# A change to a kernel

A Trainium2 kernel in Tile. Each change is traced through the code before it is run; then its result is given, and at the end why.

## The inputs

From the reference program:

~~~python
D_MODEL = 1024
BATCH = 1
SEQ = 256
DEPTH = 2
CTX_LEN = 256
GRID_W = 64
MLA_HEADS = 8
QK_NOPE_DIM = 64
QK_ROPE_DIM = 32
QK_HEAD_DIM = QK_NOPE_DIM + QK_ROPE_DIM
V_HEAD_DIM = 64
Q_LORA_RANK = 256
KV_LORA_RANK = 128
MLA_OUT = MLA_HEADS * V_HEAD_DIM
CONV_DIM = 512
CONV_K = 3
IN_SPLITS = [Q_LORA_RANK,
             Q_LORA_RANK + KV_LORA_RANK,
             Q_LORA_RANK + KV_LORA_RANK + QK_ROPE_DIM,
             Q_LORA_RANK + KV_LORA_RANK + QK_ROPE_DIM + CONV_DIM,
             Q_LORA_RANK + KV_LORA_RANK + QK_ROPE_DIM + 2 * CONV_DIM]
D_IN = Q_LORA_RANK + KV_LORA_RANK + QK_ROPE_DIM + 3 * CONV_DIM
KV_COL_START = Q_LORA_RANK
KV_COL_END = Q_LORA_RANK + KV_LORA_RANK + QK_ROPE_DIM
MIX_WIDTH = MLA_OUT + CONV_DIM
D_FF = 2816
N_MOD = 9
ROPE_BASE = 10000.0
EPS = 1e-6
Q_BLOCK = 128
ATTN_SCALE = 1.0 / math.sqrt(QK_HEAD_DIM)
kernel_name = "hybrid_mla_shortconv_macaron_dit"
_drawn_inputs = setup_inputs
def setup_inputs(seed: int = 0) -> dict:
    key = jax.random.key(seed)
    ks = jax.random.split(key, 20)
    f32 = jnp.float32
    def dense(k, shape, fan_in, gain=1.0):
        return jax.random.normal(k, shape, f32) * (gain * fan_in ** -0.5)
    def gains(k, shape):
        return 1.0 + 0.05 * jax.random.normal(k, shape, f32)
    return {
        "x": jax.random.normal(ks[0], (BATCH, SEQ, D_MODEL), f32),
        "c": jax.random.normal(ks[1], (BATCH, D_MODEL), f32),
        "ctx": jax.random.normal(ks[2], (BATCH, CTX_LEN, D_MODEL), f32),
        "c_ctx": jax.random.normal(ks[3], (D_MODEL,), f32),
        "w_ada": dense(ks[4], (DEPTH, D_MODEL, N_MOD * D_MODEL), D_MODEL, 0.5),
        "b_ada": 0.01 * jax.random.normal(ks[5], (DEPTH, N_MOD * D_MODEL), f32),
        "norm_w": gains(ks[6], (DEPTH, 3, D_MODEL)),
        "w_ffn1_in": dense(ks[7], (DEPTH, D_MODEL, 2 * D_FF), D_MODEL),
        "w_ffn1_out": dense(ks[8], (DEPTH, D_FF, D_MODEL), D_FF),
        "w_ffn2_in": dense(ks[9], (DEPTH, D_MODEL, 2 * D_FF), D_MODEL),
        "w_ffn2_out": dense(ks[10], (DEPTH, D_FF, D_MODEL), D_FF),
        "w_in": dense(ks[11], (DEPTH, D_MODEL, D_IN), D_MODEL),
        "q_norm_w": gains(ks[12], (DEPTH, Q_LORA_RANK)),
        "kv_norm_w": gains(ks[13], (DEPTH, KV_LORA_RANK)),
        "w_uq": dense(ks[14], (DEPTH, Q_LORA_RANK, MLA_HEADS * QK_HEAD_DIM), Q_LORA_RANK),
        "w_ukv": dense(ks[15], (DEPTH, KV_LORA_RANK, MLA_HEADS * (QK_NOPE_DIM + V_HEAD_DIM)), KV_LORA_RANK),
        "conv_w": dense(ks[16], (DEPTH, CONV_K, CONV_DIM), CONV_K),
        "w_out": dense(ks[17], (DEPTH, MIX_WIDTH, D_MODEL), MIX_WIDTH),
        "final_norm_w": gains(ks[18], (D_MODEL,)),
    }
def setup_inputs(seed=0):
    import zlib
    import numpy as np
    out = dict(_drawn_inputs(seed))
    spreads = {}
    factors = {'ctx': 3.66, 'b_ada': 3.235, 'q_norm_w': 8.0, 'kv_norm_w': 8.0}
    for name, (base, spread) in spreads.items():
        noise = np.random.default_rng([zlib.crc32(name.encode()), seed]).standard_normal(out[name].shape)
        drawn = base * np.exp(spread * noise) if base else spread * noise
        out[name] = __import__('jax').numpy.asarray(drawn.astype(out[name].dtype))
    for name, factor in factors.items():
        out[name] = (out[name] * factor).astype(out[name].dtype)
    return out
~~~

## The kernel

This version passes the check below.

~~~python
import math
from contextlib import ExitStack, nullcontext
import numpy as np
import concourse.bass as bass
import concourse.tile as tile
from concourse import mybir
from concourse._compat import with_exitstack
from concourse.masks import make_identity
F32 = mybir.dt.float32
F32R = mybir.dt.float32r
AF = mybir.ActivationFunctionType
ALU = mybir.AluOpType
AX = mybir.AxisListType
PSUM = bass.MemoryType.PSUM
P = 128
D = 1024
NKT = D // P
T = 256
TT = 2 * T
DEPTH = 2
HEADS = 8
NOPE = 64
ROPE = 32
QKD = NOPE + ROPE
VD = 64
QR = 256
KVR = 128
CONV = 512
DFF = 2816
NPAIR = DFF // P
HALF = NPAIR // 2
NMOD = 9
EPS = 1e-6
GRID_W = 64
ROPE_BASE = 10000.0
WCH = 1024
BUFS = {"h": 8, "a1": 4, "a2": 4, "a3": 4, "g": 3, "kq": 4, "wraw": 3, "whi": 5, "wlo": 5}
TBUFS = {"tmp": 2, "pr": 4, "cv": 2, "qf": 2}
HID = ("a1", "a2", "a3")
FILL = (0.9, 1.6)
AHEAD = (28, 32)
SKEW = 3
SKEW_IN = 1
NMM = 4
BURST = (5.0, 4.0)
KEYS_AT = (0, 1)
TAIL = 3
POOLED = 4
LAG = 2
NAHEAD = 2
EARLY = 6
LEAD = 1
EARLY_AT = (1, 1, 2, 2, 3, 3)
NT1 = 3
PACE = (1.75, 1.0, 1.4, 0.9)
@with_exitstack
def tile_kernel(ctx: ExitStack, tc: tile.TileContext, xT, ctxT, cT, cR, w_ada, b_ada, norm_w,
                f1i, f1o, f2i, f2o, f2r, w_in, qn_w, kvn_w, w_uq, w_ukv, conv_w, w_out, fin_w,
                qtab, out):
    nc = tc.nc
    def pool(name, bufs, **kw):
        return ctx.enter_context(tc.tile_pool(name=name, bufs=bufs, **kw))
    const = pool("const", 1)
    xp = pool("xp", 1)
    sp = pool("sp", 4)
    wp = pool("wp", 2)
    tp = pool("tp", 2)
    small = pool("small", 2)
    psm = pool("psm", NMM, space=PSUM)
    psn = pool("psn", 8 - NMM, space=PSUM)
    def slot(tag, name, shape=(P, WCH), dtype=F32):
        return sp.tile(list(shape), dtype, tag=tag, name=name, bufs=BUFS[tag])
    def pair(tag, name):
        t = slot(tag, name, (P, 2, TT), F32R)
        return t[:, 0, :], t[:, 1, :]
    def row(tag, name):
        return tp.tile([P, TT], F32, tag=tag, name=name, bufs=TBUFS[tag])
    def f32(ap):
        return ap.bitcast(F32)
    urgent = []
    def load(dst, src):
        with tc.issue_after(urgent[-1].ins) if urgent else nullcontext():
            return nc.sync.dma_start(dst, src)
    ident = const.tile([P, P], F32, name="ident")
    make_identity(nc, ident)
    mean_col = {}
    for n in (D, QR, KVR):
        mean_col[n] = const.tile([P, 1], F32, name=f"mean{n}")
        nc.vector.memset(mean_col[n], 1.0 / n)
    mhalf = const.tile([P, 4], F32, name="mhalf")
    nc.vector.memset(mhalf, -0.5)
    sel = const.tile([P, 2], F32, name="sel")
    nc.vector.tensor_copy(sel, ident[:, 0:2])
    for j in range(1, 4):
        nc.vector.tensor_tensor(sel, sel, ident[:, 32 * j:32 * j + 2], ALU.add)
    c_sb = const.tile([P, NKT, 2], F32, name="c_sb")
    nc.sync.dma_start(c_sb, cT)
    sc_pad = slot("g", "sc_pad")[:, 0:NKT * 32].rearrange("p (k c) -> p k c", c=32)
    nc.gpsimd.memset(sc_pad, 0.0)
    nc.scalar.activation(sc_pad[:, :, 0:2], c_sb, AF.Silu)
    scb = const.tile([P, 2, D], F32, name="scb")
    nw = const.tile([P, DEPTH, 3, NKT], F32, name="nw")
    ba = const.tile([P, DEPTH, NMOD, NKT], F32, name="ba")
    qnw = const.tile([P, DEPTH, 2], F32, name="qnw")
    kvnw = const.tile([P, DEPTH], F32, name="kvnw")
    cw = const.tile([P, DEPTH, 4, 3], F32, name="cw")
    qtb = const.tile([P, TT], F32, name="qtb")
    Xall = xp.tile([P, NKT, TT], F32, name="X")
    X = [Xall[:, m, :] for m in range(NKT)]
    first = [[const.tile([P, 2], F32, name=f"first{m}_{ct}") for ct in range(NKT)] for m in range(2)]
    def ada_first(ct):
        bank = psn.tile([P, TT], F32, tag="psn", name="psa")
        ps = bank[:, 0:T].rearrange("p (m c) -> p m c", c=P)
        for m in range(2):
            wt = slot(HID[m], "waf")
            waf = load(wt, w_ada[0, m, ct])
            for kt in (0, 2, 4, 6, 1, 3, 5, 7):
                j = kt // 2
                nc.tensor.matmul(ps[32 * j:32 * j + 32, m, :], sc_pad[:, kt, :], wt[:, kt * P:(kt + 1) * P],
                                 start=(kt % 2 == 0), stop=(kt % 2 == 1), tile_position=(0, 32 * j))
        st = row("cv", "ast")[:, 0:T].rearrange("p (m c) -> p m c", c=P)
        nc.scalar.copy(st, ps)
        return waf, st, bank[:, T:T + 4].rearrange("p (m c) -> p m c", c=2)
    def ada_first_end(ct, st, pt):
        for m in range(2):
            nc.tensor.matmul(pt[:, m, :], st[:, m, :], sel, start=True, stop=True)
        nc.vector.tensor_scalar_add(first[0][ct], pt[:, 0, :], ba[:, 0, 0, ct:ct + 1])
        md = first[1][ct]
        nc.vector.tensor_scalar(md, pt[:, 1, :], ba[:, 0, 1, ct:ct + 1], 1.0, ALU.add, ALU.add)
        nc.vector.tensor_scalar_mul(md, md, nw[:, 0, 0, ct:ct + 1])
    mods = [[None if (d, m) < (0, 2) else const.tile([P, 2, NKT], F32, name=f"mod{d}_{m}")
             for m in range(NMOD)] for d in range(DEPTH)]
    def needed(d, m):
        return [1] if d == DEPTH - 1 and m >= 5 else [0, 1]
    def ada_chunk(d, m, ct):
        wt = slot("g", "wa")
        load(wt, w_ada[d, m, ct])
        md = mods[d][m]
        for s in needed(d, m):
            junk = slot("g", "junk")
            nc.vector.scalar_tensor_tensor(junk, wt, 1.0, scb[:, s, :], ALU.mult, ALU.mult,
                                           accum_out=md[:, s, ct:ct + 1])
        if ct == NKT - 1:
            for s in needed(d, m):
                nc.vector.tensor_tensor(md[:, s, :], md[:, s, :], ba[:, d, m, :], ALU.add)
                if m % 3 == 1:
                    nc.vector.scalar_tensor_tensor(md[:, s, :], md[:, s, :], 1.0, nw[:, d, m // 3, :],
                                                   ALU.add, ALU.mult)
                if m in (2, 8):
                    nc.vector.tensor_scalar_mul(md[:, s, :], md[:, s, :], 0.5)
    def mod(d, m, s, kt):
        return first[m][kt][:, s:s + 1] if (d, m) < (0, 2) else mods[d][m][:, s, kt:kt + 1]
    ada_queue = [(d, m, ct) for d in range(DEPTH) for m in range(NMOD) for ct in range(NKT) if (d, m) >= (0, 2)]
    ada_due = [0.0]
    def ada(n, after):
        ada_due[0] += n
        while ada_due[0] >= 1:
            ada_due[0] -= 1
            if ada_queue:
                with tc.issue_after(after.ins):
                    ada_chunk(*ada_queue.pop(0))
    def ada_until(d, m):
        while ada_queue and ada_queue[0][:2] <= (d, m):
            ada_chunk(*ada_queue.pop(0))
    turn, pooled = [0], [False]
    def wload(src, n, tags=("whi", "wlo"), by=None):
        raw = slot("wraw", "wraw")[:, :n]
        load(raw, src)
        if by is not None:
            nc.vector.tensor_tensor(raw, raw, by, ALU.mult)
        w = [slot(t, "w" + p, dtype=F32R)[:, :n] for t, p in zip(tags, ("hi", "lo"))]
        turn[0] += 1
        if not (pooled[0] and turn[0] % POOLED == 0):
            split(*w, raw)
            return w
        nc.scalar.copy(w[0], raw)
        for a in range(0, n, TT):
            c = slice(a, a + TT)
            nc.gpsimd.tensor_tensor(w[1][:, c], raw[:, c], f32(w[0][:, c]), ALU.subtract)
        return w
    last_mm = [None]
    def mm3(ps, w, x, start, stop):
        nc.tensor.matmul(ps, w[0], x[0], start=start, stop=False)
        nc.tensor.matmul(ps, w[0], x[1], start=False, stop=False)
        last_mm[0] = nc.tensor.matmul(ps, w[1], x[0], start=False, stop=stop)
        return last_mm[0]
    def split(hi, lo, src, eng=nc.vector):
        nc.scalar.copy(hi, src)
        return eng.tensor_tensor(lo, src, f32(hi), ALU.subtract)
    def rstd(sqs, n_mean, ncols, name):
        nt = ncols // P
        ss = psn.tile([P, 4], F32, tag="psn", name="psn_s")
        for t in range(nt):
            for i, sq in enumerate(sqs):
                nc.tensor.matmul(ss[:, t:t + 1], sq[:, t * P:(t + 1) * P], mean_col[n_mean],
                                 start=(i == 0), stop=(i == len(sqs) - 1))
        v = small.tile([P, 4], F32, tag="v", name="v")
        nc.vector.tensor_scalar_add(v[:, :nt], ss[:, :nt], EPS)
        r = small.tile([P, 4], F32, tag="r", name="r")
        nc.gpsimd.tensor_tensor(r[:, :nt], v[:, :nt], mhalf[:, :nt], ALU.pow)
        R = psn.tile([P, TT], F32, tag="psn", name="psn_r")
        for t in range(nt):
            nc.tensor.matmul(R[:, t * P:(t + 1) * P], r[:, t:t + 1].broadcast_to([P, P]), ident, start=True, stop=True)
        return R[:, :ncols]
    class Norm:
        def __init__(self, d, i, streams):
            self.d, self.i, self.streams = d, i, streams
            self.acc = {s: small.tile([P, T], F32, tag=f"acc{s}", name=f"acc{s}", bufs=1) for s in streams}
            self.sums = {s: [self.acc[s]] for s in streams}
            self.H = None
            self.AX = []
        def ahead(self, m, s):
            hi, lo = pair(("a3", "kq")[m % 2], "ax")
            split(hi[:, 0:4], lo[:, 0:4], mod(self.d, 3 * self.i, s, m).broadcast_to([P, 4]))
            a, x = mod(self.d, 3 * self.i + 1, s, m), X[m][:, s * T:(s + 1) * T]
            nc.scalar.activation(hi[:, 4:4 + T], x, AF.Copy, scale=a)
            nc.vector.scalar_tensor_tensor(lo[:, 4:4 + T], x, a, f32(hi[:, 4:4 + T]), ALU.mult, ALU.subtract)
            self.AX.append((hi, lo))
        def add(self, m, s):
            xs = X[m][:, s * T:(s + 1) * T]
            if m == 0:
                nc.scalar.activation(self.acc[s], xs, AF.Square)
                return
            sq = small.tile([P, T], F32, tag="sq", name="sq")
            nc.scalar.activation(sq, xs, AF.Square)
            if m == NKT - 1 and len(self.streams) == 1:
                self.sums[s].append(sq)
            else:
                nc.vector.tensor_tensor(self.acc[s], self.acc[s], sq, ALU.add)
        def finish(self, s):
            R = rstd(self.sums[s], D, T, "n")
            if self.AX:
                self.R = row("qf", "R")[:, :T]
                nc.scalar.copy(self.R, R)
            for kt in range(NKT):
                self.apply(s, R, kt)
        def apply(self, s, R, kt):
            d, i, cs = self.d, self.i, slice(s * T, (s + 1) * T)
            x = X[kt][:, cs]
            if self.H is None:
                self.H = [pair("h", "h") for _ in range(NKT)]
            hi, lo = (h[:, cs] for h in self.H[kt])
            t1 = small.tile([P, T], F32, tag="t1", name="t1", bufs=NT1)
            nc.vector.scalar_tensor_tensor(t1, x, mod(d, 3 * i + 1, s, kt), R, ALU.mult, ALU.mult)
            nc.scalar.activation(hi, t1, AF.Identity, bias=mod(d, 3 * i, s, kt))
            nc.vector.scalar_tensor_tensor(lo, t1, mod(d, 3 * i, s, kt), f32(hi), ALU.add, ALU.subtract)
    def spans(streams, apart):
        if apart:
            return [(s * T, (s + 1) * T) for s in streams]
        return [(streams[0] * T, (streams[-1] + 1) * T)]
    def product(ps, w, xs, c, first=True, last=True):
        for k, x in enumerate(xs):
            mm3(ps, [v[:, k * P:(k + 1) * P] for v in w], [v[:, c[0]:c[1]] for v in x],
                first and k == 0, last and k == len(xs) - 1)
    def mmtile(c):
        return psm.tile([P, TT], F32, tag="mm", name="mm")[:, :c[1] - c[0]]
    def into_x(d, gate, streams, src, xs, nxt, pace=0):
        n = len(xs)
        held = {}
        if nxt is not None and nxt.d < DEPTH and len(streams) == 1:
            ada_until(nxt.d, 3 * nxt.i + 1)
        def block(b):
            i = b // NKT
            if i not in held:
                held[i] = wload(src(i), WCH)
            return [v[:, b % NKT * P:(b % NKT + 1) * P] for v in held[i]]
        for ms in (range(0, NKT - SKEW), range(NKT - SKEW, NKT)):
            apart = nxt is not None and ms.stop == NKT
            if apart and nxt.d < DEPTH:
                ada_until(nxt.d, 3 * nxt.i + 1)
            for c in spans(streams, apart):
                for m in ms:
                    pt = mmtile(c)
                    for k in range(n):
                        mm3(pt, block(m * n + k), [v[:, c[0]:c[1]] for v in xs[k]], k == 0, k == n - 1)
                    for s in streams:
                        if c[0] <= s * T < c[1]:
                            xm = X[m][:, s * T:(s + 1) * T]
                            end = nc.vector.scalar_tensor_tensor(xm, pt[:, s * T - c[0]:(s + 1) * T - c[0]],
                                                                 mod(d, gate, s, m), xm, ALU.mult, ALU.add)
                            if nxt is not None:
                                nxt.add(m, s)
                                if nxt.d < DEPTH and len(streams) == 1:
                                    nxt.ahead(m, s)
                    if not apart:
                        ada(0.7 * pace, end)
                if apart:
                    nxt.finish(c[0] // T)
    def gated(d, wi, j, nrm, streams):
        H = nrm.H
        done = [early.pop(0) for _ in range(2)] if early else None
        if not done:
            w = [wload(wi[d, j, gu], WCH) for gu in range(2)]
        hid = pair(HID[j % HALF % 3], "hid")
        if nrm.AX and j < NAHEAD:
            ps = [psn.tile([P, TT], F32, tag="psn", name="psf") if j == 0 else mmtile((0, TT)) for _ in range(2)]
            wb = small.tile([P, 2], F32, tag="wb", name="wb")
            f = []
            for gu in range(2):
                product(ps[gu][:, 0:T + 4], w[gu], nrm.AX, (0, T + 4))
                nc.scalar.copy(wb[:, gu:gu + 1], ps[gu][:, 0:1])
                f.append(row("pr", "f")[:, 0:T])
                nc.vector.tensor_tensor(f[gu], ps[gu][:, 4:4 + T], nrm.R, ALU.mult)
            nc.scalar.activation(f[0], f[0], AF.Silu, bias=wb[:, 0:1])
            nc.vector.scalar_tensor_tensor(f[1], f[1], wb[:, 1:2], f[0], ALU.add, ALU.mult)
            return hid, split(*[x[:, T:TT] for x in hid], f[1])
        for c in spans(streams, j < SKEW_IN and not done):
            ps = done or [mmtile(c) for _ in range(2)]
            if not done:
                for gu in range(2):
                    product(ps[gu], w[gu], H, c)
            sg = row("pr", "sg")[:, :c[1] - c[0]]
            nc.scalar.activation(sg, ps[0], AF.Silu)
            nc.vector.tensor_tensor(sg, sg, ps[1], ALU.mult)
            end = split(*[x[:, c[0]:c[1]] for x in hid], sg)
        return hid, end
    def ffn(d, wi, wo, gate, nrm, streams, nxt, pace):
        for half in range(2):
            hid = []
            for jj in range(HALF):
                x, end = gated(d, wi, half * HALF + jj, nrm, streams)
                hid.append(x)
                ada(pace, end)
            ada_until(d, gate)
            into_x(d, gate, streams, lambda i: wo[d, half, i], hid, nxt if half else None, pace)
    def ffn_end(d, wi, wr, gate, nrm):
        ada_until(d, gate)
        parts = [(tt, h) for tt in range(2) for h in range(2)]
        gb = slot("g", "gb")
        fwb = slot("g", "fwb")
        load(fwb, fin_w.broadcast_to([P, D]))
        xt, acc = {}, {}
        def spread(h, after):
            ps = mmtile((0, TT))
            for k in range(4):
                with tc.issue_after(after.ins):
                    nc.tensor.matmul(ps[:, k * P:(k + 1) * P], mod(d, gate, 1, 4 * h + k).broadcast_to([P, P]), ident,
                                     start=True, stop=True)
            nc.scalar.copy(gb[:, h * TT:(h + 1) * TT], ps)
        def turn_x(part, tag, after):
            tt, h = part
            ps = mmtile((0, TT))
            for k in range(4):
                with tc.issue_after(after.ins):
                    nc.tensor.transpose(ps[:, k * P:(k + 1) * P], X[4 * h + k][:, T + tt * P:T + (tt + 1) * P], ident)
            xt[part] = row(tag, "xt")
            nc.scalar.copy(xt[part], ps)
        def gather(part, k, x, w):
            tt, h = part
            ps = acc[part]
            cs, fs = slice(T + tt * P, T + (tt + 1) * P), slice(h * TT, (h + 1) * TT)
            end = mm3(ps, [v[:, cs] for v in x], [v[:, fs] for v in w], k == 0, k == NPAIR - 1)
            if k == 0 and part == parts[-1]:
                for i in range(4):
                    nc.tensor.matmul(ps[:, i * P:(i + 1) * P], X[4 * h + i][:, cs], ident, start=False, stop=False)
            return end
        hid, w = {}, {}
        for j in range(NPAIR):
            hid[j], end = gated(d, wi, j, nrm, [1])
            if j == 1:
                for h in range(2):
                    spread(h, last_mm[0])
            if j == 2:
                for part in parts:
                    acc[part] = psn.tile([P, TT], F32, tag="psn", name="pse")
            if 6 <= j < 9:
                turn_x(parts[j - 6], ("cv", "cv", "qf")[j - 6], last_mm[0])
            k = j - LAG
            if 0 <= j - 1:
                w[j - 1] = wload(wr[j - 1], WCH, by=gb)
            if 0 <= k < NPAIR - TAIL:
                for part in parts:
                    gather(part, k, hid[k], w[k])
        w[NPAIR - 1] = wload(wr[NPAIR - 1], WCH, by=gb)
        ms = small.tile([P, 4], F32, tag="ms", name="ms", bufs=1)
        z = {}
        for i, part in enumerate(parts):
            tt, h = part
            if i == 0:
                for p in parts[:2]:
                    for k in range(NPAIR - TAIL, NPAIR - 1):
                        gather(p, k, hid[k], w[k])
            with tc.issue_after(end.ins) if tt else nullcontext():
                for k in range(NPAIR - 1 if tt == 0 else NPAIR - TAIL, NPAIR):
                    end = gather(part, k, hid[k], w[k])
            x = acc[part]
            if part in xt:
                x = xt[part]
                nc.vector.tensor_tensor(x, acc[part], x, ALU.add)
            nc.scalar.activation(row("pr", "sqz"), x, AF.Square, scale=1.0 / math.sqrt(D), accum_out=ms[:, i:i + 1])
            z[h] = row("pr", "z") if part not in xt else x
            nc.vector.tensor_tensor(z[h], x, fwb[:, h * TT:(h + 1) * TT], ALU.mult)
            if h == 0:
                nc.vector.tensor_scalar_add(ms[:, i:i + 1], ms[:, i:i + 1], EPS)
                continue
            v = small.tile([P, 4], F32, tag="v", name="v")
            nc.vector.tensor_tensor(v[:, 0:1], ms[:, i:i + 1], ms[:, i - 1:i], ALU.add)
            r = small.tile([P, 4], F32, tag="r", name="r")
            nc.gpsimd.tensor_tensor(r[:, 0:1], v[:, 0:1], mhalf[:, 0:1], ALU.pow)
            nc.scalar.activation(z[0], z[0], AF.Copy, scale=r[:, 0:1])
            nc.vector.tensor_scalar_mul(z[1], z[1], r[:, 0:1])
            for hh, eng in ((0, nc.scalar), (1, nc.sync)):
                eng.dma_start(out[tt * P:(tt + 1) * P, hh * TT:(hh + 1) * TT], z[hh])
    def mixer(d, H, last, nxt):
        pooled[0] = True
        qs = [1] if last else [0, 1]
        q0 = qs[0] * T
        nq = len(qs) * T
        def proj(t):
            w = wload(w_in[d, t], WCH)
            pt = mmtile((q0, TT))
            product(pt, w, H, (q0, TT))
            return pt
        ckv = row("tmp", "ckv")
        sq = row("pr", "sqk")
        K = [pair("kq", "k") for _ in range(2)]
        w = [wload(w_in[d, t], WCH) for t in range(2)]
        for c in spans([0, 1], True):
            cs = slice(*c)
            ps = mmtile(c)
            product(ps, w[0], H, c)
            nc.scalar.copy(ckv[:, cs], ps)
            nc.scalar.activation(sq[:, cs], ckv[:, cs], AF.Square)
            ps = mmtile(c)
            product(ps, w[1], H, c)
            k1 = small.tile([P, T], F32, tag="t1", name="k1", bufs=NT1)
            k2 = small.tile([P, T], F32, tag="t1", name="k2", bufs=NT1)
            nc.vector.scalar_tensor_tensor(k1[64:96], ps[96:128], math.sqrt(QKD), qtb[96:128, cs], ALU.mult, ALU.mult)
            nc.vector.scalar_tensor_tensor(k2[64:96], ps[64:96], math.sqrt(QKD), qtb[64:96, cs], ALU.mult, ALU.mult)
            nc.vector.tensor_tensor(k2[64:96], k2[64:96], k1[64:96], ALU.add)
            split(K[0][0][64:96, cs], K[0][1][64:96, cs], k2[64:96])
        for k, r in ((K[0], 96), (K[1], 64), (K[1], 96)):
            for part, src in zip(k, K[0]):
                nc.sync.dma_start(f32(part[r:r + ROPE]), f32(src[64:96]))
        R = rstd([sq], KVR, TT, "kv")
        nc.vector.scalar_tensor_tensor(ckv, ckv, kvnw[:, d:d + 1], R, ALU.mult, ALU.mult)
        ckvn = pair("g", "ckvn")
        split(*ckvn, ckv)
        cq, sqq = [], []
        for i in range(2):
            ps = proj(2 + i)
            c = row("qf", "cq")[:, :nq]
            nc.scalar.copy(c, ps)
            cq.append(c)
            sq = row("pr", "sqq")[:, :nq]
            nc.scalar.activation(sq, c, AF.Square)
            sqq.append(sq)
        R = rstd(sqq, QR, nq, "q")
        cqn = []
        for i in range(2):
            nc.vector.scalar_tensor_tensor(cq[i], cq[i], qnw[:, d, i:i + 1], R, ALU.mult, ALU.mult)
            c = [x[:, :nq] for x in pair("g", "cqn")]
            split(*c, cq[i])
            cqn.append(c)
        MIX = [None] * 8
        def proj_steps(t):
            w = wload(w_in[d, t], WCH)
            pt = mmtile((q0, TT))
            for k in range(NKT):
                after = yield
                with tc.issue_after(after.ins) if after else nullcontext():
                    mm3(pt, [v[:, k * P:(k + 1) * P] for v in w], [v[:, q0:] for v in H[k]], k == 0, k == NKT - 1)
            return pt
        def conv(c):
            pg = yield from proj_steps(4 + 3 * c)
            g = row("cv", "g")[:, :nq]
            nc.scalar.copy(g, pg)
            px = yield from proj_steps(5 + 3 * c)
            nc.vector.tensor_tensor(g, g, px, ALU.mult)
            u = g.rearrange("p (s t) -> p s t", t=T)
            y = row("cv", "y")[:, :nq]
            yv = y.rearrange("p (s t) -> p s t", t=T)
            nc.scalar.activation(y, g, AF.Copy, scale=cw[:, d, c, 1:2])
            nc.vector.scalar_tensor_tensor(yv[:, :, 1:T], u[:, :, 0:T - 1], cw[:, d, c, 0:1], yv[:, :, 1:T],
                                           ALU.mult, ALU.add)
            nc.vector.scalar_tensor_tensor(yv[:, :, 0:T - 1], u[:, :, 1:T], cw[:, d, c, 2:3], yv[:, :, 0:T - 1],
                                           ALU.mult, ALU.add)
            pb = yield from proj_steps(6 + 3 * c)
            nc.vector.tensor_tensor(y, y, pb, ALU.mult)
            MIX[4 + c] = pair("a2", "mixc")
            split(*[x[:, q0:] for x in MIX[4 + c]], y)
        def convs():
            for c in range(4):
                yield from conv(c)
        steps = convs()
        for _ in range(1 + AHEAD[last]):
            next(steps)
        wv = wload(w_ukv[d, :, 512:1024], 512)
        vs = [slot(tag, "v", (P, 2, TT)) for tag in ("whi", "wlo")]
        V = [vs[tt // 2][:, tt % 2, :] for tt in range(4)]
        for tt in range(4):
            ps = psn.tile([P, TT], F32, tag="psn", name="psv")
            mm3(ps, [c[:, tt * P:(tt + 1) * P] for c in ckvn], wv, True, True)
            nc.scalar.copy(V[tt], ps)
        raw = slot("wraw", "wkraw")[:, 0:512]
        load(raw, w_ukv[d, :, 0:512])
        wk = pair("wraw", "wk")
        split(*wk, raw)
        def keys(t):
            ps = psn.tile([P, TT], F32, tag="psn", name="psk")
            mm3(ps, [w[:, t * P:(t + 1) * P] for w in wk], ckvn, True, True)
            return ps
        def keys_to(e, ps):
            split(K[e][0][0:NOPE], K[e][1][0:NOPE], ps[e * NOPE:(e + 1) * NOPE, :])
        def queries(h):
            raw = wp.tile([P, T], F32, tag="qraw", name="qraw")
            load(raw, w_uq[d, h])
            w = [wp.tile([P, T], F32R, tag=f"q{x}", name=f"wq{x}") for x in ("hi", "lo")]
            split(*w, raw)
            ps = psn.tile([P, TT], F32, tag="psn", name="psq")[:, :nq]
            for i in range(2):
                mm3(ps, [x[:, i * P:(i + 1) * P] for x in w], cqn[i], i == 0, i == 1)
            qf = row("qf", "qf")[:, :nq]
            nc.vector.tensor_tensor(qf, ps, qtb[:, q0:], ALU.mult)
            q = [x[:, :nq] for x in pair("kq", "q")]
            split(*q, qf)
            return q
        due = [BURST[last]]
        def filler(after):
            due[0] += FILL[last]
            while due[0] >= 1:
                due[0] -= 1
                try:
                    steps.send(after)
                except StopIteration:
                    due[0] = -1e9
        def scores(h, s, q):
            nk = TT if s else T
            probs = []
            for qt in range(2):
                qc = s * T - q0 + qt * P
                ps = psn.tile([P, TT], F32, tag="psn", name="pss")[:, :nk]
                filler(mm3(ps, [x[:, qc:qc + P] for x in q], [x[:, :nk] for x in K[h % 2]], True, True))
                nm = small.tile([P, 2], F32, tag="nm", name="nm", bufs=6)
                nc.vector.tensor_reduce(nm[:, 0:1], ps, op=ALU.max, axis=AX.X, negate=True)
                pr = row("pr", "pr")[:, :nk]
                nc.scalar.activation(pr, ps, AF.Exp, bias=nm[:, 0:1], accum_out=nm[:, 1:2])
                rc = small.tile([P, 1], F32, tag="rc", name="rc", bufs=6)
                nc.vector.reciprocal(rc, nm[:, 1:2])
                nc.vector.tensor_scalar_mul(pr, pr, rc)
                probs.append(pr)
            return probs
        def turned(s, probs):
            nk = TT if s else T
            pT = slot("a3", "pT", (P, 4, T))[:, :nk // P, :]
            for qt, pr in enumerate(probs):
                pt = psn.tile([P, TT], F32, tag="psn", name="pst")[:, :nk]
                for kt in range(nk // P):
                    end = nc.tensor.transpose(pt[:, kt * P:(kt + 1) * P], pr[:, kt * P:(kt + 1) * P], ident)
                filler(end)
                to = pT[:, :, qt * P:(qt + 1) * P]
                nc.scalar.copy(to, pt.rearrange("p (k t) -> p k t", t=P))
            return pT
        def attend(h, s, pT):
            t = h // 2
            nkt = 4 if s else 2
            ps = psn.tile([P, TT], F32, tag="psn", name="pso")[:, :T]
            for kt in range(nkt):
                r0 = kt % 2 * VD
                end = nc.tensor.matmul(ps[r0:r0 + VD, :], V[kt][:, h * VD:(h + 1) * VD], pT[:, kt, :],
                                       start=kt < 2, stop=kt >= nkt - 2, tile_position=(0, r0))
            filler(end)
            r = slice(h % 2 * VD, (h % 2 + 1) * VD)
            o = small.tile([P, T], F32, tag="t1", name="o1", bufs=NT1)[r]
            nc.scalar.copy(o, ps[VD:P])
            f = small.tile([P, T], F32, tag="sq", name="o2")[r]
            nc.vector.tensor_tensor(f, ps[0:VD], o, ALU.add)
            cs = slice(s * T, (s + 1) * T)
            if MIX[t] is None:
                MIX[t] = pair("a1", "mixa")
            split(MIX[t][0][r, cs], MIX[t][1][r, cs], f, nc.gpsimd)
        units = [(h, s) for h in range(HEADS) for s in qs]
        st1, st2 = {}, {}
        q = {0: queries(0)}
        for i in range(len(units) + 2):
            if i < len(units):
                h, s = units[i]
                if i == 0:
                    ps = keys(0)
                    keys_to(0, ps)
                    keys_to(1, ps)
                if s == KEYS_AT[last] and h % 2 and h + 1 < HEADS:
                    ps = keys(h // 2 + 1)
                    keys_to(0, ps)
                if s == qs[-1] and h + 1 < HEADS:
                    q[h + 1] = queries(h + 1)
                st1[i] = scores(h, s, q[h])
                if s == qs[-1] and h % 2 and h + 1 < HEADS:
                    keys_to(1, ps)
            if i >= 1 and i - 1 < len(units):
                st2[i - 1] = turned(units[i - 1][1], st1.pop(i - 1))
            if i >= 2:
                attend(*units[i - 2], st2.pop(i - 2))
        for _ in steps:
            pass
        pooled[0] = False
        ada_until(d, 5)
        order = (4, 5, 6, 7, 0, 1, 2, 3)
        into_x(d, 5, qs, lambda i: w_out[d, i], [MIX[k] for k in order], nxt)
    ends = {}
    for ct in range(LEAD):
        waf, *ends[ct] = ada_first(ct)
    nc.sync.dma_start(nw, norm_w)
    nc.sync.dma_start(ba, b_ada)
    for s, src in ((0, ctxT), (1, xT)):
        for a in (0, 4):
            nc.sync.dma_start(Xall[:, a:a + 4, s * T:(s + 1) * T],
                              src[a * P:(a + 4) * P, :].rearrange("(k p) t -> p k t", p=P))
    sums = [row("pr", "sums") for _ in range(2)]
    for s in range(2):
        for i in range(2):
            sq = slot("kq", "sq0", (P, 4, T))
            nc.scalar.activation(sq, Xall[:, 4 * i:4 * i + 4, s * T:(s + 1) * T], AF.Square)
            nc.vector.reduce_sum(sums[i][:, s * T:(s + 1) * T], sq.rearrange("p m t -> p t m"), axis=AX.X)
    R0 = row("tmp", "R0")
    nc.scalar.copy(R0, rstd(sums, D, TT, "n"))
    nrm = Norm(0, 0, [0, 1])
    early, at, we = [], [], []
    for ct in range(NKT + 1):
        while len(we) < EARLY and ct >= EARLY_AT[len(we)]:
            e = len(we)
            we.append(wload(f1i[0, e // 2, e % 2], WCH, ("whi", "wlo") if e < 4 else ("kq", "kq")))
        if ct < NKT and ct not in ends:
            waf, *ends[ct] = ada_first(ct)
        if ct >= 1:
            kt = ct - 1
            ada_first_end(kt, *ends[kt])
            for s in range(2):
                nrm.apply(s, R0[:, s * T:(s + 1) * T], kt)
            for e, w in enumerate(we):
                if e == len(early):
                    early.append((psm if e < 4 else psn).tile([P, TT], F32, tag="mm" if e < 4 else "psn", name="mme"))
                    at.append(0)
                for k in range(at[e], ct):
                    mm3(early[e], [v[:, k * P:(k + 1) * P] for v in w], nrm.H[k], k == 0, k == NKT - 1)
                at[e] = ct
    urgent.append(waf)
    for t, src in ((qnw, qn_w), (kvnw, kvn_w), (cw, conv_w), (qtb, qtab)):
        load(t, src)
    for s in range(2):
        load(scb[:, s, :], cR[s:s + 1, :].broadcast_to([P, D]))
    nc.scalar.activation(scb, scb, AF.Silu)
    for d in range(DEPTH):
        last = d == DEPTH - 1
        prev, nrm = nrm, Norm(d, 1, [0, 1])
        ffn(d, f1i, f1o, 2, prev, [0, 1], nrm, PACE[2 * d])
        qs = [1] if last else [0, 1]
        H, nrm = nrm.H, Norm(d, 2, qs)
        mixer(d, H, last, nrm)
        prev, nrm = nrm, None if last else Norm(d + 1, 0, qs)
        if last:
            ffn_end(d, f2i, f2r, 8, prev)
        else:
            ffn(d, f2i, f2o, 8, prev, qs, nrm, PACE[2 * d + 1])
def _tables():
    f = np.float32
    t = np.arange(T)
    inv = f(ROPE_BASE) ** (-np.arange(0, ROPE // 2, 2, dtype=f) / f(ROPE // 2))
    ar = (t // GRID_W).astype(f)[:, None] * inv
    ac = (t % GRID_W).astype(f)[:, None] * inv
    cos = np.concatenate([np.cos(ar), np.cos(ar), np.cos(ac), np.cos(ac)], 1).T
    sin = np.concatenate([-np.sin(ar), np.sin(ar), -np.sin(ac), np.sin(ac)], 1).T
    one, none = np.ones((ROPE, T), f), np.zeros((ROPE, T), f)
    cos, sin = np.concatenate([one, cos], 1), np.concatenate([none, sin], 1)
    q = np.concatenate([np.ones((NOPE, TT), f), cos, sin]) * f(1.0 / math.sqrt(QKD))
    return q.astype(f)
def _layout(i):
    i = {k: np.asarray(v) for k, v in i.items()}
    a = {}
    a["xT"] = i["x"][0].T
    a["ctxT"] = i["ctx"][0].T
    a["cT"] = np.stack([i["c_ctx"], i["c"][0]], -1).reshape(NKT, P, 2).transpose(1, 0, 2)
    a["cR"] = np.stack([i["c_ctx"], i["c"][0]])
    w = i["w_ada"].reshape(DEPTH, D, NMOD, NKT, P).transpose(0, 2, 3, 4, 1)
    f = w[0, 0:2].reshape(2, NKT, P, NKT, P).transpose(0, 1, 4, 3, 2).reshape(2, NKT, P, D)
    a["w_ada"] = np.concatenate([np.concatenate([f, w[0, 2:]])[None], w[1:]])
    a["b_ada"] = i["b_ada"].reshape(DEPTH, NMOD, NKT, P).transpose(3, 0, 1, 2)
    a["norm_w"] = i["norm_w"].reshape(DEPTH, 3, NKT, P).transpose(3, 0, 1, 2)
    for n in ("1", "2"):
        a[f"f{n}i"] = i[f"w_ffn{n}_in"].reshape(DEPTH, NKT, P, 2, NPAIR, P).transpose(0, 4, 3, 2, 1, 5).reshape(
            DEPTH, NPAIR, 2, P, D)
        m = DEPTH if n == "1" else DEPTH - 1
        o = i[f"w_ffn{n}_out"][:m].reshape(m, 2, HALF, P, NKT, P).transpose(0, 1, 4, 2, 3, 5)
        a[f"f{n}o"] = o.reshape(m, 2, HALF, NKT, P, P).transpose(0, 1, 2, 4, 3, 5).reshape(m, 2, HALF, P, D)
    a["f2r"] = i["w_ffn2_out"][DEPTH - 1].reshape(NPAIR, P, D)
    w = i["w_in"]
    q, kv = QR, QR + KVR
    pe, b = kv + ROPE, kv + ROPE
    swap = np.concatenate([np.arange(8, 16), np.arange(8), np.arange(24, 32), np.arange(16, 24)])
    wpe = w[:, :, kv:pe]
    tiles = [w[:, :, q:kv],
             np.concatenate([np.zeros((DEPTH, D, 64), w.dtype), wpe, wpe[:, :, swap]], -1),
             w[:, :, 0:P], w[:, :, P:QR]]
    for c in range(4):
        for o in (CONV, 2 * CONV, 0):
            tiles.append(w[:, :, b + o + c * P:b + o + (c + 1) * P])
    a["w_in"] = np.stack([t.reshape(DEPTH, NKT, P, P).transpose(0, 2, 1, 3).reshape(DEPTH, P, D) for t in tiles], 1)
    a["qn_w"] = i["q_norm_w"].reshape(DEPTH, 2, P).transpose(2, 0, 1)
    a["kvn_w"] = i["kv_norm_w"].T
    u = i["w_uq"].reshape(DEPTH, QR, HEADS, QKD)
    u = np.concatenate([u, u[..., NOPE:][..., swap]], -1)
    a["w_uq"] = u.reshape(DEPTH, 2, P, HEADS, P).transpose(0, 3, 2, 1, 4).reshape(DEPTH, HEADS, P, 2 * P)
    k = i["w_ukv"].reshape(DEPTH, P, HEADS, 2, 64)
    a["w_ukv"] = k.transpose(0, 1, 3, 2, 4).reshape(DEPTH, P, 1024)
    a["conv_w"] = i["conv_w"].reshape(DEPTH, 3, 4, P).transpose(3, 0, 2, 1)
    o = i["w_out"].reshape(DEPTH, 2, 4, P, NKT, P)[:, ::-1]
    a["w_out"] = o.transpose(0, 4, 3, 1, 2, 5).reshape(DEPTH, NKT, P, D)
    a["fin_w"] = i["final_norm_w"].reshape(1, D)
    a["qtab"] = _tables()
    return {k: np.ascontiguousarray(v) for k, v in a.items()}
def kernel(**inputs):
    import concourse.bacc as _bacc
    import concourse.tile as _tile
    from concourse.bass_utils import run_bass_kernel_spmd as _run
    nc = _bacc.Bacc("TRN2", target_bir_lowering=False, num_devices=1, dynamic_dma_scratch_size=1024)
    arrays, args = {}, {}
    for name, a in _layout(inputs).items():
        arrays[f"in_{name}"] = a
        args[name] = nc.dram_tensor(f"in_{name}", a.shape, mybir.dt.from_np(a.dtype), kind="ExternalInput").ap()
    o = nc.dram_tensor("out_0", (T, D), F32, kind="ExternalOutput").ap()
    with _tile.TileContext(nc, schedule_with_timeline_sim=True) as tc:
        tile_kernel(tc, out=o, **args)
    r = _run(nc, [arrays], core_ids=[0])
    return np.ascontiguousarray(r.results[0]["out_0"]).reshape(1, T, D)
~~~

## The check

Each version is built for the chip and then run in the instruction-level simulator with its race detector on. The run must end, and the outputs must be finite and agree with the reference within bounds. A version can fail by a data race, a semaphore race, a deadlock, NaN or inf, wrong values, a read of memory that it has not written, or a refusal by the build. The simulator fills memory that was never written with NaN and refuses most reads of bytes that still belong to an earlier tile. Tile gives a tile its slot at its first write; tiles of one tag take their slots in the order in which the code first writes them, while other ready work may be reordered; a deadlock over slots is found when the kernel is built. The race detector takes semaphore waits and drains, with what follows from them, as order. Queue order serves between TensorE's matmuls and transposes, except in the row-tile case below; on another engine it does not order a compute instruction's write after an earlier compute instruction's read, whatever the distance. It also counts as data races, when nothing orders them, two engines on one PSUM bank and 32-partition quadrant, reads included; two matmuls from different row tiles of one tiling mode into one bank and quadrant; and two Pool instructions in which different Q7 cores both read or both write the same 16 partitions, the cores being counted from each operand's start partition. A wait on an engine's compute instruction covers its earlier compute instructions. Most reads of SBUF or PSUM bytes last written under another tensor's name are refused, padding included.

## Change 1, to the kernel above

~~~diff
--- before.py
+++ after.py
@@ -34,7 +34,7 @@
 GRID_W = 64
 ROPE_BASE = 10000.0
 WCH = 1024
-BUFS = {"h": 8, "a1": 4, "a2": 4, "a3": 4, "g": 3, "kq": 4, "wraw": 3, "whi": 5, "wlo": 5}
+BUFS = {"h": 1, "a1": 4, "a2": 4, "a3": 4, "g": 3, "kq": 4, "wraw": 3, "whi": 5, "wlo": 5}
 TBUFS = {"tmp": 2, "pr": 4, "cv": 2, "qf": 2}
 HID = ("a1", "a2", "a3")
 FILL = (0.9, 1.6)
@@ -52,7 +52,9 @@
 LEAD = 1
 EARLY_AT = (1, 1, 2, 2, 3, 3)
 NT1 = 3
-PACE = (1.75, 1.0, 1.4, 0.9)
+PACE = ((0.95, 1.8), (0.9, 1.6), (1.1, 2.0))
+FAST_FROM = 4
+FAST_STEP = 2
 @with_exitstack
 def tile_kernel(ctx: ExitStack, tc: tile.TileContext, xT, ctxT, cT, cR, w_ada, b_ada, norm_w,
                 f1i, f1o, f2i, f2o, f2r, w_in, qn_w, kvn_w, w_uq, w_ukv, conv_w, w_out, fin_w,
@@ -238,7 +240,8 @@
             d, i, cs = self.d, self.i, slice(s * T, (s + 1) * T)
             x = X[kt][:, cs]
             if self.H is None:
-                self.H = [pair("h", "h") for _ in range(NKT)]
+                self.all = slot("h", "h", (P, NKT, 2, TT), F32R)
+                self.H = [(self.all[:, k, 0, :], self.all[:, k, 1, :]) for k in range(NKT)]
             hi, lo = (h[:, cs] for h in self.H[kt])
             t1 = small.tile([P, T], F32, tag="t1", name="t1", bufs=NT1)
             nc.vector.scalar_tensor_tensor(t1, x, mod(d, 3 * i + 1, s, kt), R, ALU.mult, ALU.mult)
@@ -254,7 +257,7 @@
                 first and k == 0, last and k == len(xs) - 1)
     def mmtile(c):
         return psm.tile([P, TT], F32, tag="mm", name="mm")[:, :c[1] - c[0]]
-    def into_x(d, gate, streams, src, xs, nxt, pace=0):
+    def into_x(d, gate, streams, src, xs, nxt, pace=(0, 0)):
         n = len(xs)
         held = {}
         if nxt is not None and nxt.d < DEPTH and len(streams) == 1:
@@ -283,7 +286,7 @@
                                 if nxt.d < DEPTH and len(streams) == 1:
                                     nxt.ahead(m, s)
                     if not apart:
-                        ada(0.7 * pace, end)
+                        ada(pace[1], end)
                 if apart:
                     nxt.finish(c[0] // T)
     def gated(d, wi, j, nrm, streams):
@@ -314,13 +317,100 @@
             nc.vector.tensor_tensor(sg, sg, ps[1], ALU.mult)
             end = split(*[x[:, c[0]:c[1]] for x in hid], sg)
         return hid, end
+    def moving_sums(H):
+        out = [[] for _ in range(4)]
+        tags = iter(("kq", "kq", "kq", "kq", "kq", "cv", "qf", "tmp"))
+        def put(i, x):
+            tag = next(tags)
+            hi, lo = pair("kq", "ts") if tag == "kq" else [
+                tp.tile([P, TT], F32R, tag=tag, name="ts", bufs=TBUFS[tag]) for _ in range(2)]
+            split(hi, lo, x)
+            out[i] += [(hi[:, k * T:(k + 1) * T], lo[:, k * T:(k + 1) * T]) for k in range(2)]
+        def sub(to, a, b, op=ALU.subtract):
+            nc.vector.tensor_tensor(to.rearrange("p (k t) -> p k t", t=T), a, b, op)
+        for p in range(2):
+            def h(i, s, part):
+                return f32(H[:, 4 * i + 2 * p:4 * i + 2 * p + 2, part, s * T:(s + 1) * T])
+            def v(x):
+                return x.rearrange("p (k t) -> p k t", t=T)
+            x, y = row("pr", "tx"), row("pr", "ty")
+            sub(x, h(0, 1, 0), h(0, 0, 0))
+            sub(y, h(0, 1, 1), h(0, 0, 1))
+            sub(x, v(x), v(y), ALU.add)
+            put(0, x)
+            x2 = row("pr", "tx")
+            sub(x2, h(1, 1, 0), v(x))
+            sub(x2, v(x2), h(1, 1, 1), ALU.add)
+            put(1, x2)
+            x, y = row("pr", "tx"), row("pr", "ty")
+            sub(x, h(1, 1, 0), h(0, 1, 0))
+            sub(y, h(1, 1, 1), h(0, 1, 1))
+            sub(x, v(x), v(y), ALU.add)
+            put(2, x)
+            x = row("pr", "tx")
+            sub(x, h(1, 0, 0), v(x2))
+            sub(x, v(x), h(1, 0, 1), ALU.add)
+            put(3, x)
+        return out
+    def gated_fast(d, wi, j, H, sums):
+        g, u = (slot("wraw", "wraw") for _ in range(2))
+        load(g, wi[d, j, 0])
+        load(u, wi[d, j, 1])
+        a, b = slice(0, TT), slice(TT, WCH)
+        def parts(src):
+            n = src.shape[-1]
+            w = [slot(t, "w" + p, dtype=F32R)[:, :n] for t, p in (("whi", "hi"), ("wlo", "lo"))]
+            split(*w, src)
+            return w
+        wg = parts(g)
+        w22 = parts(u[:, b])
+        nc.vector.tensor_tensor(g[:, a], g[:, a], u[:, a], ALU.subtract)
+        nc.vector.tensor_tensor(u[:, a], u[:, a], u[:, b], ALU.add)
+        nc.vector.tensor_tensor(u[:, b], u[:, b], g[:, a], ALU.subtract)
+        s12 = parts(u)
+        nc.vector.tensor_tensor(g[:, b], g[:, b], u[:, b], ALU.subtract)
+        s34 = parts(g)
+        h = [[[(x[0][:, s * T:(s + 1) * T], x[1][:, s * T:(s + 1) * T]) for x in H[4 * i:4 * i + 4]] for s in range(2)]
+             for i in range(2)]
+        def times(ps, w, half, xs, start):
+            for k in range(4):
+                c = half * TT + k * P
+                mm3(ps, [v[:, c:c + P] for v in w], xs[k], start and k == 0, k == 3)
+        A, B = (mmtile((0, T)) for _ in range(2))
+        C = psn.tile([P, TT], F32, tag="psn", name="psg")[:, :T]
+        p, q, c = (row("pr", n) for n in ("pg", "qg", "sg"))
+        l, r = slice(0, T), slice(T, TT)
+        hid = pair(HID[j % HALF % 3], "hid")
+        times(A, wg, 0, h[0][0], True)
+        nc.scalar.copy(p[:, l], A)
+        times(C, wg, 1, h[1][0], True)
+        nc.vector.tensor_tensor(c[:, l], C, p[:, l], ALU.add)
+        times(A, s12, 1, sums[1], False)
+        nc.scalar.copy(q[:, l], A)
+        times(B, s12, 0, sums[0], True)
+        nc.scalar.copy(p[:, r], B)
+        times(A, s34, 0, sums[2], False)
+        nc.vector.tensor_tensor(q[:, r], A, p[:, r], ALU.add)
+        times(B, s34, 1, h[1][1], False)
+        nc.vector.tensor_tensor(c[:, r], B, q[:, l], ALU.add)
+        nc.scalar.activation(c, c, AF.Silu)
+        times(A, w22, 0, sums[3], False)
+        nc.vector.tensor_tensor(c[:, r], c[:, r], q[:, r], ALU.mult)
+        nc.vector.tensor_tensor(c[:, l], c[:, l], A, ALU.mult)
+        return hid, split(*hid, c)
     def ffn(d, wi, wo, gate, nrm, streams, nxt, pace):
         for half in range(2):
             hid = []
             for jj in range(HALF):
-                x, end = gated(d, wi, half * HALF + jj, nrm, streams)
+                j = half * HALF + jj
+                if j == FAST_FROM - 2:
+                    sums = moving_sums(nrm.all)
+                if j >= FAST_FROM and (j - FAST_FROM) % FAST_STEP == 0:
+                    x, end = gated_fast(d, wi, j, nrm.H, sums)
+                else:
+                    x, end = gated(d, wi, j, nrm, streams)
                 hid.append(x)
-                ada(pace, end)
+                ada(pace[0], end)
             ada_until(d, gate)
             into_x(d, gate, streams, lambda i: wo[d, half, i], hid, nxt if half else None, pace)
     def ffn_end(d, wi, wr, gate, nrm):
@@ -651,7 +741,7 @@
         if last:
             ffn_end(d, f2i, f2r, 8, prev)
         else:
-            ffn(d, f2i, f2o, 8, prev, qs, nrm, PACE[2 * d + 1])
+            ffn(d, f2i, f2o, 8, prev, qs, nrm, PACE[1])
 def _tables():
     f = np.float32
     t = np.arange(T)
~~~

### Trace

**Step 1. The diff, hunk by hunk.**
- `BUFS["h"]` goes from 8 to 1. Every other count stays, `"kq": 4` among them.
- `PACE` becomes three pairs. `FAST_FROM = 4` and `FAST_STEP = 2` are new.
- `Norm.apply`: one tile `self.all` of shape (P, 8, 2, 512) F32R under tag `h`, with `self.H` as views of it.
- `into_x`: the default pace is `(0, 0)`, and `ada(pace[1], end)` is called.
- `moving_sums`: eight hi/lo pairs under tags `kq`, `cv`, `qf`, `tmp`, with scratch in `pr`.
- `gated_fast`: tags `wraw`, `whi`, `wlo`, `pr` and the hid tags; PSUM tiles A and B in `mm`, C in `psn`.
- `ffn`: dispatch at j = 4, 6, ..., 20, with `sums` made at j = 2.
- Last call: `PACE[1]`.

**Step 2. Tag `h`.** The old cost was 8 slots of 2·512·4 = 4096 bytes, so 32768 bytes. The new cost is one slot of 8·2·512·4 = 32768 bytes. Space does not grow. Question: does the single slot make a Norm's first write wait on a later reader? The norm of the mixer is first written in `nxt.finish` inside the second `into_x` of `ffn`, after every `gated` and `gated_fast` has read the earlier H. The norm after that is first written in the mixer's `into_x`, after `for _ in steps: pass`. All readers of the old tile precede and depend on nothing in the new one, so this closes.

**Step 3. Paces.** `ffn` is called with `PACE[2 * d]`, index 0 or 2, and with `PACE[1]`; three entries suffice. `ada(pace[0], end)` and `ada(pace[1], end)` index a pair in both cases, and the mixer's call without a pace takes `(0, 0)`. Needed modulations are still forced by `ada_until(d, gate)` and by `ada_until(nxt.d, 3 * nxt.i + 1)`. Nothing wrong here.

**Step 4. `moving_sums`, operands.** `h(i, s, part)` selects `H[:, 4i+2p : 4i+2p+2, part, s*T:(s+1)*T]`, shape [128, 2, 256]. `to.rearrange("p (k t) -> p k t", t=T)` is also [128, 2, 256]. For p = 1, i = 1 the index runs 6:8, inside NKT = 8. All are SBUF float32 views from partition 0, so the two inputs start in one quadrant. H was written under the same tile name by both streams' `apply`, since `ffn` is only called with streams [0, 1]. The operands are legal and written.

**Step 5. `moving_sums`, slots.** Which tag does each of the eight `put` calls draw? The source is `iter(("kq", "kq", "kq", "kq", "kq", "cv", "qf", "tmp"))`. By hand:
- p = 0: `put(0)` kq tile 1; `put(1)` kq tile 2; `put(2)` kq tile 3; `put(3)` kq tile 4.
- p = 1: `put(0)` kq tile 5; `put(1)` two `cv` rows; `put(2)` two `qf` rows; `put(3)` two `tmp` rows.

The row tags have 2 slots each, as needed. For `kq`, `pair` makes one tile (P, 2, TT) per call: `t = slot(tag, name, (P, 2, TT), F32R)`. That is one slot per pair, not half of one, so five tiles ask for `bufs=BUFS["kq"]`, which is 4.

Is any of tiles 1 to 4 free before tile 5 is first written? Their readers are the `times` calls. Tile 1 is `sums[0]` k = 0, 1, read by `times(B, s12, 0, sums[0], True)` in every `gated_fast`, at j = 4, 6, 8, 10 of half 0 and j = 12 to 20 of half 1. Tile 2 is read by `times(A, s12, 1, sums[1], False)`, tile 3 by `sums[2]`, tile 4 by `sums[3]`, over the same trips. Each release follows all accessors of the tile, so the earliest release comes after j = 20.

Tile 5 is first written by `nc.scalar.copy(hi, src)` in `split`, within the j = 2 trip. It holds `sums[0]` k = 2, 3, which the j = 4 `times(B, s12, 0, ...)` reads at k = 2. So tile 5 waits for a slot held until j = 20 is done, and j = 4 waits for tile 5.

**Step 6. Can a different holder break that cycle?** Earlier `kq` users at d = 0 are `sq0`, released after `reduce_sum`, and the early weights for e = 4, 5, four tiles read to the end of the ct loop by `mm3(early[e], ...)`. They free their slots before, giving exactly four to `moving_sums`. No slot becomes a fifth. Nor can reordering help, since one tag's first writes keep code order, and the dependence runs through data: B's accumulation at j = 4 needs k = 2. The cycle stands for the first `ffn`, on every schedule.

**Step 7. `gated_fast`, weights.** `whi` takes wg, w22, s12, s34: four of 5, and `wlo` likewise. `g` and `u` take two of three `wraw` slots. Overwrites of `g` and `u` in place follow the splits that read them, tracked by Tile. No cycle there.

**Step 8. `gated_fast`, arithmetic.** With W11, W12 the gate halves and W21, W22 the up halves: g_a = W11−W21, u_a = W21+W22, u_b = W22−W11+W21, g_b = W12−u_b. The moving terms are T0 = h01−h00, T1 = h11−T0, T2 = h11−h01, T3 = h10−T1. A runs W11·h00, then + u_b·T1 (copied to `q[:, l]`), then + g_a·T2; adding P = u_a·T0 gives up on stream 1. B = P + g_b·h11 plus `q[:, l]` gives gate on stream 1. A + W22·T3 gives up on stream 0. C plus W11·h00 gives gate on stream 0. The algebra is right, and `start=False` continues only banks that this function opened with `start and k == 0`.

**Step 9. PSUM.** A, B and C are separate bank-sized tiles; reads between accumulation steps are ordered against the matmuls by Tile. Each vector operation has at most one PSUM input. Nothing fails here.

**Step 10. Weighing.** One fault was found: five long-lived `kq` pairs against four slots, certain and met when instructions are scheduled at build time. The allocated sizes do not grow, so no refusal for space comes before it. The forecast is a slot deadlock in the first `ffn`, at the p = 1 `put(0)`.

Verdict before the run: it deadlocks (chance of passing: 3 in 100).

### Result

The version deadlocked.

~~~text
DeadlockException: Deadlock detected!
Tile qraw_4693 (needed by I-4694, InstDMACopy from kernel.py::85) is waiting for a slot of tag 'qraw' (without tag= or offset=, a tile's tag is its name) of pool 'wp' (bufs=2); all of that tag's slots are held by qraw_4401, qraw_4546.
Tile wqhi_4403 (needed by I-4405, InstTensorCopy from kernel.py::190) is waiting for a slot of tag 'qhi' of pool 'wp' (bufs=2); all of that tag's slots are held by wqhi_4192, wqhi_4267.
Tile ts_719 (needed by I-720, InstTensorCopy from kernel.py::190) is waiting for a slot of tag 'kq' of pool 'sp' (bufs=4); all of that tag's slots are held by ts_691, ts_697, ts_705, ts_711.
Tile wraw_1175 (needed by I-1176, InstDMACopy from kernel.py::85) is waiting for a slot of tag 'wraw' (without tag= or offset=, a tile's tag is its name) of pool 'sp' (bufs=3); all of that tag's slots are held by wraw_1037, wraw_1038, wraw_1169.
Tile sg_1026 (needed by I-1027, InstActivation from kernel.py::316) is waiting for a slot of tag 'pr' of pool 'tp' (bufs=4); all of that tag's slots are held by pg_858, qg_859, sg_860, tx_714.
Tile mm_1061 (needed by I-1068, InstMatmult from kernel.py::185) is waiting for a slot of tag 'mm' (without tag= or offset=, a tile's tag is its name) of pool 'psm' (bufs=4); all of that tag's slots are held by mm_855, mm_856, mm_976, mm_977.
Tile whi_1052 (needed by I-1054, InstTensorCopy from kernel.py::190) is waiting for a slot of tag 'whi' (without tag= or offset=, a tile's tag is its name) of pool 'sp' (bufs=5); all of that tag's slots are held by whi_1041, whi_1045, whi_839, whi_846, whi_851.
If the tiles on a line above must be live at the same time, raise bufs= for their tag or give some of them another tag.
  line 811, in kernel: with _tile.TileContext(nc, schedule_with_timeline_sim=True) as tc:
~~~

## Trying a fix

Steps 5 and 6 found this fault: ts_719 is the fifth `kq` pair, and ts_691, ts_697, ts_705 and ts_711 are tiles 1 to 4. The other waiting lines queue behind it. A repair needs one slot elsewhere; `a3` has four and `HID` uses three per half.

~~~diff
--- before.py
+++ after.py
@@ -320,8 +320,8 @@
     def moving_sums(H):
         out = [[] for _ in range(4)]
-        tags = iter(("kq", "kq", "kq", "kq", "kq", "cv", "qf", "tmp"))
+        tags = iter(("kq", "kq", "kq", "kq", "a3", "cv", "qf", "tmp"))
         def put(i, x):
             tag = next(tags)
-            hi, lo = pair("kq", "ts") if tag == "kq" else [
+            hi, lo = pair(tag, "ts") if tag in BUFS else [
                 tp.tile([P, TT], F32R, tag=tag, name="ts", bufs=TBUFS[tag]) for _ in range(2)]
             split(hi, lo, x)
~~~

Four `kq` pairs and one `a3` pair then fit. Each half writes `a3` at jj = 2, 5 and 8, so three slots suffice beside the long-lived sum, once the first half's `into_x` frees its tiles. Mixer `pT` tiles lie outside that span. No allocation grows, whereas a fifth `kq` slot costs 4096 bytes in a nearly full SBUF. The remaining risk is a fault in `gated_fast` that the deadlock hid, in ordering or values. Chance of passing: 87 in 100.

The patched version stopped with an error in the simulator.

~~~text
RuntimeError: I-888: start=False matmul into mm_855 outside an open accumulation group in that PSUM bank (none started, already stopped, or the data belongs to another group): missing start=True?
~~~

### A second try, on top of the first

The slot deadlock is gone; the first patch held, and a second fault that it hid now shows. In `times`, `mm3(..., start and k == 0, k == 3)` sets `stop` on the fourth product of every call. `times(A, wg, 0, h[0][0], True)` therefore opens and closes a group. The next call on that tile, `times(A, s12, 1, sums[1], False)`, begins with `start=False` outside any open group, likely I-888 into mm_855. `times(A, s34, ...)`, `times(B, s34, ...)` and `times(A, w22, ...)` repeat the slip. The `times` of the change set it off. A repair can give every continuation a legal group. Moving `stop` alone would leave `A` and `B` read while their groups are open, which no printed result shows accepted. Complete groups with the running sums kept in `p` and `q` avoid that dependence and keep the seven products.

~~~diff
--- before.py
+++ after.py
@@ -386,16 +386,19 @@
         times(C, wg, 1, h[1][0], True)
         nc.vector.tensor_tensor(c[:, l], C, p[:, l], ALU.add)
-        times(A, s12, 1, sums[1], False)
-        nc.scalar.copy(q[:, l], A)
+        times(A, s12, 1, sums[1], True)
+        nc.vector.tensor_tensor(q[:, l], A, p[:, l], ALU.add)
         times(B, s12, 0, sums[0], True)
         nc.scalar.copy(p[:, r], B)
-        times(A, s34, 0, sums[2], False)
-        nc.vector.tensor_tensor(q[:, r], A, p[:, r], ALU.add)
-        times(B, s34, 1, h[1][1], False)
+        times(A, s34, 0, sums[2], True)
+        nc.vector.tensor_tensor(p[:, l], A, q[:, l], ALU.add)
+        nc.vector.tensor_tensor(q[:, r], p[:, l], p[:, r], ALU.add)
+        times(B, s34, 1, h[1][1], True)
         nc.vector.tensor_tensor(c[:, r], B, q[:, l], ALU.add)
+        nc.vector.tensor_tensor(c[:, r], c[:, r], p[:, r], ALU.add)
         nc.scalar.activation(c, c, AF.Silu)
-        times(A, w22, 0, sums[3], False)
+        times(A, w22, 0, sums[3], True)
         nc.vector.tensor_tensor(c[:, r], c[:, r], q[:, r], ALU.mult)
-        nc.vector.tensor_tensor(c[:, l], c[:, l], A, ALU.mult)
+        nc.vector.tensor_tensor(q[:, l], A, p[:, l], ALU.add)
+        nc.vector.tensor_tensor(c[:, l], c[:, l], q[:, l], ALU.mult)
         return hid, split(*hid, c)
     def ffn(d, wi, wo, gate, nrm, streams, nxt, pace):
~~~

Every `times` call now starts and stops its own group, and each result is read before Tile lets the next group overwrite it. `q[:, l]`, then `p[:, l]`, carry the running sum that `A` held; `p[:, r]` carries what `B` held. Each added operation has at most one PSUM input, and no tile is added, so slots and space stay as they were. The remaining risk is a wrong term in the sums or rounding beyond the bounds; the algebra recounts correctly. Chance of passing: 90 in 100.

The patched version passed the check.

The run confirms that the two patches together pass the check; neither was run on a chip, and the second was not run alone. For the check, they cure both faults. Given up are the chained accumulation in `A` and `B`, one scalar copy that becomes a vector addition, and three further vector operations; the seven products stay.

## Why change 1 failed

The rule, that a tag's live tiles may not outnumber its `bufs`, comes from the message. Before the change, no set of `kq` tiles that had to be live together passed four: the four early-weight tiles, in each mixer two K pairs beside query pairs whose slots freed as the heads went by, and at the end of the last mixer the four pairs that `ahead` draws for odd `m`.

The second rule is the simulator's, as the message puts it, for the matmuls of this kernel: a `start=False` matmul must find an open accumulation group in its PSUM bank, and `stop` closes it. Before the change, each accumulation set `stop` at its end, as `product` and `into_x` do at their last k. On a chip this second fault would likely not show: the Trainium skill's page "PSUM — Partial Sum Buffer" gives `last_mm` no observable effect and keeps the written bits set until the next `first_mm`, so later products would still add.

On a chip. The build stops while the instructions are being ordered, so no program exists and nothing reaches a chip.

The trace in hindsight. For the deadlock, steps 5 and 6 decided it and hold: the count of `kq` draws, the first fast product that needs the fifth pair, and the lack of any other holder or order that frees a slot. The `wraw` and `whi` counts of step 7 are right in themselves.

Step 8 missed the second fault. It checked that this function opened each bank that `start=False` continues, but not that `k == 3` had already closed the group; step 9's "Nothing fails here" and step 10's "One fault was found" inherit that. The algebra of step 8 holds: the patched version keeps the same terms, with the sums formed outside PSUM, and its values passed.

To carry over. When a change keeps a set of tiles live across a loop, count its draws per tag, one slot per allocation, against `bufs`, and check whether anything that must run before a held slot frees needs the tile that draws past the limit. Where a helper issues part of an accumulation, follow `stop` as well as `start` across its calls.
